# A change to a kernel

A Trainium2 kernel in Tile. Each change is traced through the code before it is run; then its result is given, and at the end why.

## The inputs

From the reference program:

~~~python
D_MODEL = 1024
BATCH = 1
SEQ = 1024
DEPTH = 2
RET_HEADS = 4
RET_DK = 64
RET_DV = 128
RET_CHUNK = 128
RET_THETA = 10000.0
DSA_HEADS = 8
DSA_KV_HEADS = 2
DSA_DH = 64
DSA_ROT = DSA_DH // 4
ROPE_THETA = 500000.0
IDX_HEADS = 4
IDX_DH = 64
IDX_ROT = IDX_DH // 4
TOPK_MAX = 256
Q_BLOCK = 128
GLA_HEADS = 4
GLA_DK = 64
GLA_DV = 128
GLA_RANK = 16
GLA_TAU = 16.0
GLA_CHUNK = 64
N_BRANCH = 3
RMS_EPS = 1e-6
RET_W = RET_HEADS * RET_DV
DSA_W = DSA_HEADS * DSA_DH
GLA_W = GLA_HEADS * GLA_DV
IN_WIDTH = sum(w for _, w in IN_SPLITS)
kernel_name = "hybrid_retention_dsa_gla_gated_merge"
_drawn_inputs = setup_inputs
def setup_inputs(seed: int = 0) -> dict:
    key = jax.random.key(seed)
    ks = jax.random.split(key, 16)
    D = D_MODEL
    nrm = jax.random.normal
    x = nrm(ks[0], (BATCH, SEQ, D), jnp.float32)
    c = nrm(ks[1], (BATCH, D), jnp.float32)
    positions = (jnp.arange(SEQ, dtype=jnp.int32)[None, :]
                 + jax.random.randint(ks[2], (BATCH, 1), 0, 4096, dtype=jnp.int32))
    ada_w = nrm(ks[3], (DEPTH, D, 3 * D), jnp.float32) * (0.1 * D ** -0.5)
    ada_b = nrm(ks[4], (DEPTH, 3 * D), jnp.float32) * 0.02
    pre_norm = 1.0 + 0.05 * nrm(ks[5], (DEPTH, D), jnp.float32)
    post_norm = 1.0 + 0.05 * nrm(ks[6], (DEPTH, D), jnp.float32)
    w_in = nrm(ks[7], (DEPTH, D, IN_WIDTH), jnp.float32) * (D ** -0.5)
    gla_w_lr = nrm(ks[8], (DEPTH, GLA_RANK, GLA_HEADS * GLA_DK), jnp.float32) * (GLA_RANK ** -0.5)
    gla_b_lr = 0.1 * nrm(ks[9], (DEPTH, GLA_HEADS * GLA_DK), jnp.float32)
    w_br_ret = nrm(ks[10], (DEPTH, RET_W, D), jnp.float32) * (RET_W ** -0.5)
    w_br_dsa = nrm(ks[11], (DEPTH, DSA_W, D), jnp.float32) * (DSA_W ** -0.5)
    w_br_gla = nrm(ks[12], (DEPTH, GLA_W, D), jnp.float32) * (GLA_W ** -0.5)
    w_out = nrm(ks[13], (DEPTH, D, D), jnp.float32) * (D ** -0.5)
    return {"x": x, "c": c, "positions": positions, "ada_w": ada_w, "ada_b": ada_b,
            "pre_norm": pre_norm, "post_norm": post_norm, "w_in": w_in,
            "gla_w_lr": gla_w_lr, "gla_b_lr": gla_b_lr, "w_br_ret": w_br_ret,
            "w_br_dsa": w_br_dsa, "w_br_gla": w_br_gla, "w_out": w_out}
def setup_inputs(seed=0):
    import zlib
    import numpy as np
    out = dict(_drawn_inputs(seed))
    spreads = {}
    factors = {'pre_norm': 5.45,
     'post_norm': 8.0,
     'gla_w_lr': 7.748,
     'gla_b_lr': 49.143,
     'w_br_dsa': 5.296}
    for name, (base, spread) in spreads.items():
        noise = np.random.default_rng([zlib.crc32(name.encode()), seed]).standard_normal(out[name].shape)
        drawn = base * np.exp(spread * noise) if base else spread * noise
        out[name] = __import__('jax').numpy.asarray(drawn.astype(out[name].dtype))
    for name, factor in factors.items():
        out[name] = (out[name] * factor).astype(out[name].dtype)
    return out
~~~

## The kernel

This version passes the check below. Parts that the changes do not touch are left out, as marked.

~~~python
import math
from contextlib import ExitStack
import concourse.bass as bass
import concourse.tile as tile
from concourse import mybir
from concourse._compat import with_exitstack
FT = mybir.dt.float32
FR = mybir.dt.float32r
BF = mybir.dt.bfloat16
U8 = mybir.dt.uint8
I32 = mybir.dt.int32
AF = mybir.ActivationFunctionType
OP = mybir.AluOpType
S = 1024
TOPK = 256
D = 1024
NB = 8
DEPTH = 2
# ... lines 19 to 21 left out
C_DQ, C_DK, C_DG = 1536, 2048, 2304
C_IQ, C_GQ, C_GK, C_GV, C_GG, C_GA, C_MG = 2816, 3140, 3396, 3652, 4164, 4676, 4692
# ... lines 24 to 59 left out
def tile_trunk(ctx: ExitStack, tc: tile.TileContext, x, c, positions, ada_w, ada_b, pre_norm, post_norm,
               w_in, gla_w_lr, gla_b_lr, w_br_ret, w_br_dsa, w_br_gla, w_out, kconst, kmask, out, dbg=None,
               depth=DEPTH):
    nc = tc.nc
    V, A, G, T, SY = nc.vector, nc.scalar, nc.gpsimd, nc.tensor, nc.sync
    PS = bass.MemoryType.PSUM
    def tap(name, ap):
        if dbg and name in dbg:
            SY.dma_start(dbg[name], ap)
    consts = ctx.enter_context(tc.tile_pool(name="consts", bufs=1))
    hpool = ctx.enter_context(tc.tile_pool(name="hpool", bufs=1))
    ring = ctx.enter_context(tc.tile_pool(name="ring", bufs=4))
    small = ctx.enter_context(tc.tile_pool(name="small", bufs=1))
    dram = ctx.enter_context(tc.tile_pool(name="dram", bufs=1, space=bass.MemoryType.DRAM))
    psum = ctx.enter_context(tc.tile_pool(name="psum", bufs=1, space=PS))
# ... lines 75 to 81 stand in the diff
        return psum.tile([128, 512], FT, tag="sc", bufs=2, name="sc")
    kc = consts.tile([128, K_END], FT, name="kc")
    SY.dma_start(kc, kconst)
    km = consts.tile([128, 512], U8, name="km")
    ident = kc[:, K_ID:K_ID + 128]
    negh = consts.tile([128, 32], FT, name="negh")
# ... lines 88 to 93 left out
    cau_inv = consts.tile([128, 128], FT, name="cau_inv")
    V.tensor_scalar(cau_inv, kc[:, K_CAU:K_CAU + 128], INVIS, None, op0=OP.mult)
    sn = consts.tile([128, NB, 40], FT, name="sn")
    nsn = consts.tile([128, NB, 40], FT, name="nsn")
    cs = consts.tile([128, NB, 40], FT, name="cs")
    hTh = hpool.tile([128, 8, S], FR, name="hTh")
# ... lines 100 to 110 stand in the diff
    V.tensor_copy(km, kmf)
    pi = p0.tile([128, NB], I32, name="pi")
    SY.dma_start(pi, positions.rearrange("o (b p) -> p (o b)", p=128), allow_slow_non_contiguous=True)
    pf = p0.tile([128, NB], FT, name="pf")
    V.tensor_copy(pf, pi)
    ang = p0.tile([128, NB, 40], FT, name="ang")
    V.tensor_tensor(out=ang, in0=pf[:, :, None].to_broadcast([128, NB, 40]),
                    in1=kc[:, None, K_FR:K_FR + 40].to_broadcast([128, NB, 40]), op=OP.mult)
    kk = p0.tile([128, NB, 40], FT, name="kk")
    V.tensor_scalar(kk, ang, 1.0 / TWO_PI, None, op0=OP.mult)
    V.tensor_scalar(kk, kk, MAGIC, None, op0=OP.add)
    V.tensor_scalar(kk, kk, MAGIC, None, op0=OP.subtract)
# ... lines 123 to 125 left out
    A.activation(sn, ang, AF.Sin)
    A.activation(ang, ang, AF.Abs)
    A.activation(cs, ang, AF.Sin, bias=halfpi, scale=-1.0)
    V.tensor_scalar(nsn, sn, -1.0, None, op0=OP.mult)
    tap("sn", sn)
# ... lines 131 to 175 stand in the diff
        return got
    def mm3(ps, ah, al, bh, bl, start, stop):
        T.matmul(ps, ah, bh, start=start, stop=False)
        T.matmul(ps, ah, bl, start=False, stop=False)
        T.matmul(ps, al, bh, start=False, stop=stop)
# ... lines 181 to 197 stand in the diff
    def make_h(pl, b, xt, rA, rS):
        ht = pl.tile([128, D], FT, tag="hht", bufs=1, name="hht")
        ss = pl.tile([128, 1], FT, tag="hss", bufs=2, name="hss")
        A.activation(ht, xt, AF.Square, accum_out=ss)
        rr = pl.tile([128, 1], FT, tag="hrr", bufs=2, name="hrr")
        rsq(rr, ss, 1, 1.0 / D, EPS)
        V.scalar_tensor_tensor(ht, xt, rr, rA, op0=OP.mult, op1=OP.mult)
        G.tensor_add(ht, ht, rS)
        tap(f"h{b}", ht)
        for hf in range(2):
            ps = tpp()
            for k in range(4):
                T.transpose(ps[:, blk(k)], ht[:, blk(hf * 4 + k)], ident)
            ks = slice(hf * 4, hf * 4 + 4)
            pv = ps.rearrange("p (k n) -> p k n", k=4)
            A.copy(hTh[:, ks, blk(b)], pv)
            V.tensor_sub(hTl[:, ks, blk(b)], pv, hTh[:, ks, blk(b)].bitcast(FT))
    def load_row(pl, l, i, tag):
        t = pl.tile([128, D], FT, tag=tag, bufs=1, name=tag)
# ... lines 217 to 223 stand in the diff
        G.tensor_mul(t[:, :, 1, :], X[:, :, 0:8], tb(sn))
# ... lines 225 to 239 stand in the diff
            T.transpose(ps[:, blk(s)], wn[:, blk(s)], ident)
# ... lines 241 to 299 stand in the diff
            ps3 = tpp()
            for a in range(2):
# ... lines 302 to 322 stand in the diff
                n = min(512, N - c0)
                for h in range(4):
# ... lines 325 to 331 stand in the diff
                        V.scalar_tensor_tensor(w[:, c0:c0 + n], r[:, :n], wh, w[:, c0:c0 + n],
                                               op0=OP.mult, op1=OP.add)
# ... lines 334 to 359 stand in the diff
                V.tensor_tensor(out=rb[:, :, 1, :], in0=pv[:, :, 0, :],
                                in1=sn[:, p, None, 0:32].to_broadcast([128, 4, 32]), op=OP.mult)
                G.tensor_add(ra, ra, rb)
                rf = ra.rearrange("p h a d -> p (h a d)")
                ps2 = tpp()
                T.transpose(ps2[:, 0:128], rf[:, 0:128], ident)
                T.transpose(ps2[:, 128:256], rf[:, 128:256], ident)
                A.copy(qT[:, blk(p)], ps2[:, 0:128])
                A.copy(kT[:, blk(p)], ps2[:, 128:256])
                for s in range(2):
                    V.tensor_scalar(kd[:, p, s * 64:(s + 1) * 64], rf[:, 128 + s * 64:192 + s * 64],
                                    kc[:, K_TE + 2 * g + s:K_TE + 2 * g + s + 1], None, op0=OP.mult)
            wv = wload(wl, [(C_RV + g * 256, 256)])
# ... lines 373 to 378 stand in the diff
                for s in range(2):
                    T.matmul(sp[s][:, 0:128], kT[s * 64:(s + 1) * 64, blk(p)], qT[s * 64:(s + 1) * 64, blk(p)],
                             start=True, stop=True)
                at = pr.tile([128, 256], FT, tag="at", bufs=2, name="at")
# ... lines 383 to 392 stand in the diff
                        T.matmul(op[s][:, 0:128], qd[s * 64:(s + 1) * 64, :], st[s * 64:(s + 1) * 64, :],
                                 start=False, stop=True)
                if p < NB - 1:
                    kv = scp()
                    for s in range(2):
                        T.matmul(kv[s * 64:(s + 1) * 64, 0:128], kd[:, p, s * 64:(s + 1) * 64], vo[:, p, blk(s)],
                                 start=True, stop=True)
                    sn_ = pr.tile([128, 128], FT, tag="st", bufs=2, name="st")
                    if p == 0:
                        V.tensor_copy(sn_, kv[:, 0:128])
                    else:
# ... lines 404 to 448 stand in the diff
                T.matmul(ps, wlr[:, blk(g)], aT[:, hs], start=True, stop=True)
                V.tensor_scalar(mn[:, hs], ps, blr[:, g:g + 1], 0.0, op0=OP.add, op1=OP.min)
                A.activation(ab[:, hs], ps, AF.Abs, bias=blr[:, g:g + 1])
            A.activation(ab, ab, AF.Exp, scale=-1.0)
            A.activation(ab, ab, AF.Ln, bias=1.0)
            V.tensor_sub(mn, mn, ab)
# ... lines 455 to 476 stand in the diff
                qs = slice(o0, o0 + 256)
                bq = bc[:, qs]
                X = pg.tile([128, 6, 256], FT, tag="X", bufs=1, name="X")
                for n, h in enumerate(LEVELS):
                    e = pg.tile([128, 256], FT, tag="e", bufs=2, name="e")
# ... lines 482 to 493 left out
                kd = pg.tile([128, 256], FT, tag="kd", bufs=2, name="kd")
# ... lines 495 to 499 left out
                for p2 in range(2):
                    p = qq * 2 + p2
                    pb = slice(p2 * 128, (p2 + 1) * 128)
# ... lines 503 to 524 left out
                    for s in range(2):
# ... lines 526 to 530 left out
                                     Xb.rearrange("p (n a h) -> p n a h", a=2, h=h)[:, :, 1, :], start=True, stop=True)
                        T.matmul(sp[:, 384:512], kT[rs, p * 128:(p + 1) * 128], qT[rs, p * 128:(p + 1) * 128],
                                 start=True, stop=True)
                        for n, h in enumerate(LEVELS):
                            hh = lambda ap: ap.rearrange("p (n h) -> p n h", h=h)
# ... lines 536 to 542 stand in the diff
                        for c in range(2):
                            if sts[c] is None:
# ... lines 545 to 565 stand in the diff
        kth = pd.tile([128, 2, S], FR, name="kth")
        ktl = pd.tile([128, 2, S], FR, name="ktl")
        v2 = pd.tile([128, NB, 2, 2, 64], FR, name="v2")
        den = pd.tile([128, NB, 8], FT, name="den")
        pe = pool(f"pe{l}")
        wk = wload(wl, [(C_DK, 256)])
        for p in range(NB):
# ... lines 573 to 576 left out
            pv = ps[:, 128:256].rearrange("p (h d) -> p h d", h=2)
            A.copy(v2[:, p, :, 0, :], pv)
            V.tensor_sub(v2[:, p, :, 1, :], pv, v2[:, p, :, 0, :].bitcast(FT))
            hl = pe.tile([128, 2, 2, 2, 64], FT, tag="khl", bufs=2, name="khl")
# ... lines 581 to 588 left out
            A.copy(ktl[:, :, blk(p)], ps2[:, 256:512].rearrange("p (n k) -> p n k", n=2))
        for cq in range(2):
            wq = wload(wl, [(C_DQ + cq * 256, 256)])
            for p in range(NB):
                ps = nat(wq, p, 256)
# ... lines 594 to 609 stand in the diff
            for _ in range(TOPK // 8):
                V.max(m8, w)
                V.match_replace(w, m8, w, TAKEN)
            V.tensor_scalar(w, w, TAKEN, NEG, op0=OP.not_equal, op1=OP.mult)
        def attend(i):
            N = (i + 1) * 128
            qn = qo[:, i, :].rearrange("p (h d) -> p h d", d=64)
            hl = pb.tile([128, 8, 2, 64], FT, tag="qhl", bufs=1, name="qhl")
            A.copy(hl[:, :, 0, :].bitcast(FR), qn)
            G.tensor_sub(hl[:, :, 1, :], qn, hl[:, :, 0, :])
            qs_ = pb.tile([128, 8, 128], FR, tag="qs", bufs=1, name="qs")
            for n in range(2):
                ps = tpp()
                for g in range(4):
# ... lines 624 to 630 stand in the diff
                    mx = pb.tile([128, 4], FT, tag="mx", bufs=4, name="mx")
                    nch = (N + 511) // 512
                    for c in range(nch):
                        w = min(512, N - c * 512)
                        ks = slice(c * 512, c * 512 + w)
# ... lines 636 to 659 left out
                A.copy(ot, O)
                on = tpp()
                for g in range(4):
                    T.matmul(on[:, g * 64:(g + 1) * 64], ot[:, blk(g)], kc[:, K_SEL:K_SEL + 64], start=True, stop=True)
                rd = pb.tile([128, 4], FT, tag="rd", bufs=2, name="rd")
# ... lines 665 to 690 stand in the diff
        yh, yl = [], []
        for k in range(8):
# ... lines 693 to 714 stand in the diff
        pw = pool(f"pw{l}")
        last = l == depth - 1
        rG = load_row(pw, l, 2, "rG")
        if not last:
            rA, rS = load_row(pw, l + 1, 1, "rA"), load_row(pw, l + 1, 0, "rS")
        for hf in range(2):
            if hf:
                yh, yl = [], []
                for k in range(8):
                    a = py.tile([128, 512], FR, tag="yh", bufs=8, name="yh")
                    b = py.tile([128, 512], FR, tag="yl", bufs=8, name="yl")
# ... lines 726 to 728 left out
                    yl.append(b)
            y2 = pw.tile([128, 4, D], FT, tag="y2", bufs=1, name="y2")
            ss = pw.tile([128, 4, 4], FT, tag="yss", bufs=2, name="yss")
            for ct_ in range(4):
                w = wload(w_out[l], [(ct_ * 256, 256)])
# ... lines 734 to 741 stand in the diff
                    sq = pw.tile([128, 256], BF, tag="ysq", bufs=1, name="ysq")
                    A.activation(sq, ps[:, :256], AF.Square, accum_out=ss[:, p, ct_:ct_ + 1])
                    if ct_ == 3:
                        b = hf * 4 + p
# ... lines 746 to 748 left out
                        xt = pw.tile([128, D], FT, tag="xt", bufs=2, name="xt")
# ... lines 750 to 761 left out
def kernel(**inputs):
# ... lines 763 to 769 left out
    for name, a in data:
        arrays[f"in_{name}"] = a
        args.append(nc.dram_tensor(f"in_{name}", a.shape, mybir.dt.from_np(a.dtype), kind="ExternalInput").ap())
    args.append(nc.dram_tensor("out_0", (1, S, D), FT, kind="ExternalOutput").ap())
# ... lines 774 to 777 left out
~~~

## The check

Each version is built for the chip and then run in the instruction-level simulator with its race detector on. The run must end, and the outputs must be finite and agree with the reference within bounds. A version can fail by a data race, a semaphore race, a deadlock, NaN or inf, wrong values, a read of memory that it has not written, or a refusal by the build. The simulator fills memory that was never written with NaN and refuses most reads of bytes that still belong to an earlier tile. Tile gives a tile its slot at its first write; tiles of one tag take their slots in the order in which the code first writes them, while other ready work may be reordered; a deadlock over slots is found when the kernel is built. The race detector takes semaphore waits and drains, with what follows from them, as order. Queue order serves between TensorE's matmuls and transposes, except in the row-tile case below; on another engine it does not order a compute instruction's write after an earlier compute instruction's read, whatever the distance. It also counts as data races, when nothing orders them, two engines on one PSUM bank and 32-partition quadrant, reads included; two matmuls from different row tiles of one tiling mode into one bank and quadrant; and two Pool instructions in which different Q7 cores both read or both write the same 16 partitions, the cores being counted from each operand's start partition. A wait on an engine's compute instruction covers its earlier compute instructions. Most reads of SBUF or PSUM bytes last written under another tensor's name are refused, padding included.

## Change 1, to the kernel above

~~~diff
--- before.py
+++ after.py
@@ -75,7 +75,9 @@
     def pool(name, bufs=1, side=None):
         return tc.alloc_tile_pool(name=name, bufs=bufs, side=side, reuse_waits="tile")
     def acc():
-        return psum.tile([128, 512], FT, tag="acc", bufs=4, name="acc")
+        return psum.tile([128, 512], FT, tag="acc", bufs=3, name="acc")
+    def otp():
+        return psum.tile([128, 512], FT, tag="o", bufs=1, name="o")
     def tpp():
         return psum.tile([128, 512], FT, tag="tp", bufs=2, name="tp")
     def scp():
@@ -100,11 +102,15 @@
     hTl = hpool.tile([128, 8, S], FR, name="hTl")
     yscr = dram.tile([2, 8, 128, S], FT, name="yscr")
     xscr = dram.tile([NB, 128, D], FT, name="xscr")
+    mscr = dram.tile([8, 128, S], FT, name="mscr")
     gscr = dram.tile([NB, 128, 512], FT, name="gscr")
     rows = dram.tile([DEPTH, 3, D], FT, name="rows")
     def rsq(dst, ssq, n, mul, eps):
         G.tensor_scalar(dst, ssq, mul, eps, op0=OP.mult, op1=OP.add)
         G.tensor_tensor(out=dst, in0=dst, in1=negh[:, :n], op=OP.pow)
+    ones = consts.tile([128, 128], FT, name="ones")
+    V.memset(ones, 1.0)
+    th = consts.tile([128, 8], FT, name="th")
     p0 = pool("p0")
     kmf = p0.tile([128, 512], FT, name="kmf")
     SY.dma_start(kmf, kmask)
@@ -131,45 +137,54 @@
     tap("cs", cs)
     ct = p0.tile([128, 8], FT, name="ct")
     SY.dma_start(ct, c.rearrange("o (k p) -> p (o k)", p=128), allow_slow_non_contiguous=True)
-    th = p0.tile([128, 8], FT, name="th")
     A.activation(th, ct, AF.Tanh, scale=0.5)
     V.scalar_tensor_tensor(th, th, 1.0, ct, op0=OP.add, op1=OP.mult)
     V.tensor_scalar(th, th, 0.5, None, op0=OP.mult)
     def row_of(ap):
         return bass.AP(tensor=ap.tensor, offset=ap.offset, ap=[[0, 128], [1, D]])
-    for l in range(depth):
-        for part in (1, 0, 2):
-            ps = (acc(), acc())
-            for k in range(8):
-                aw = p0.tile([128, D], FT, name="aw", bufs=6)
-                SY.dma_start(aw, ada_w[l, k * 128:(k + 1) * 128, part * D:(part + 1) * D])
-                for hf in range(2):
-                    T.matmul(ps[hf], th[:, k:k + 1].to_broadcast([128, 128]), aw[:, hf * 512:(hf + 1) * 512],
-                             start=k == 0, stop=k == 7)
-            br = p0.tile([128, D], FT, name="br", bufs=2)
-            SY.dma_start(br, row_of(ada_b[l, part * D:(part + 1) * D]))
-            gn = p0.tile([128, D], FT, name="gn", bufs=2)
-            if part:
-                SY.dma_start(gn, row_of((pre_norm if part == 1 else post_norm)[l]))
-            for hf in range(2):
-                s = slice(hf * 512, (hf + 1) * 512)
-                V.scalar_tensor_tensor(br[:, s], ps[hf], 1.0 if part == 1 else 0.0, br[:, s], op0=OP.add, op1=OP.add)
-            if part:
-                V.tensor_mul(br, br, gn)
-            SY.dma_start(rows[l, part:part + 1, :], br[0:1, :])
-    p0.release()
-    def wload(src, segs, nk=8, pl=None, width=256):
-        pl = pl or ring
+    rA = p0.tile([128, D], FT, name="rA")
+    rS = p0.tile([128, D], FT, name="rS")
+    bA = p0.tile([128, D], FT, name="bA")
+    bS = p0.tile([128, D], FT, name="bS")
+    gA = p0.tile([128, D], FT, name="gA")
+    aS = p0.tile([128, D], FT, name="aS")
+    pA = (acc(), acc())
+    for k in range(8):
+        aw = p0.tile([128, 2 * D], FT, name="aw", bufs=3)
+        SY.dma_start(aw, ada_w[0, k * 128:(k + 1) * 128, 0:2 * D])
+        for hf in range(2):
+            T.matmul(pA[hf], th[:, k:k + 1].to_broadcast([128, 128]), aw[:, D + hf * 512:D + (hf + 1) * 512],
+                     start=k == 0, stop=k == 7)
+        if k:
+            V.scalar_tensor_tensor(aS, aw[:, 0:D], th[:, k:k + 1], aS, op0=OP.mult, op1=OP.add)
+        else:
+            V.tensor_scalar(aS, aw[:, 0:D], th[:, 0:1], None, op0=OP.mult)
+    SY.dma_start(bA, row_of(ada_b[0, D:2 * D]))
+    SY.dma_start(gA, row_of(pre_norm[0]))
+    SY.dma_start(bS, row_of(ada_b[0, 0:D]))
+    for hf in range(2):
+        s = slice(hf * 512, (hf + 1) * 512)
+        V.scalar_tensor_tensor(rA[:, s], pA[hf], 1.0, bA[:, s], op0=OP.add, op1=OP.add)
+        pS = tpp()
+        T.matmul(pS, ones, aS[:, s], start=True, stop=True)
+        V.tensor_add(rS[:, s], pS, bS[:, s])
+    V.tensor_mul(rA, rA, gA)
+    def wload(src, segs, nk=8, keep=None):
+        width = 256 if keep is None else sum(n for _, n in segs)
         got = []
-        for q in range(nk // 4):
-            raw = pl.tile([128, 4, width], FT, tag="raw", bufs=3, name="raw")
+        for q in range(nk // 2):
+            raw = ring.tile([128, 2, 256], FT, tag="raw", bufs=3, name="raw")
             off = 0
             for c0, n in segs:
                 SY.dma_start(raw[:, :, off:off + n],
-                             src[q * 512:(q + 1) * 512, c0:c0 + n].rearrange("(k p) n -> p k n", p=128))
+                             src[q * 256:(q + 1) * 256, c0:c0 + n].rearrange("(k p) n -> p k n", p=128))
                 off += n
-            hi = pl.tile([128, 4, width], FR, tag="whi", bufs=4, name="whi")
-            lo = pl.tile([128, 4, width], FR, tag="wlo", bufs=4, name="wlo")
+            if keep is None:
+                hi = ring.tile([128, 2, 256], FR, tag="whi", bufs=6, name="whi")
+                lo = ring.tile([128, 2, 256], FR, tag="wlo", bufs=6, name="wlo")
+            else:
+                hi = keep.tile([128, 2, width], FR, name=f"khi{q}")
+                lo = keep.tile([128, 2, width], FR, name=f"klo{q}")
             A.copy(hi[:, :, :off], raw[:, :, :off])
             G.tensor_sub(lo[:, :, :off], raw[:, :, :off], hi[:, :, :off].bitcast(FT))
             got.append((hi, lo))
@@ -181,17 +196,17 @@
     def nat(w, p, n):
         ps = acc()
         for k in range(8):
-            hi, lo = w[k // 4]
+            hi, lo = w[k // 2]
             mm3(ps[:, :n], hTh[:, k, p * 128:(p + 1) * 128], hTl[:, k, p * 128:(p + 1) * 128],
-                hi[:, k % 4, :n], lo[:, k % 4, :n], k == 0, k == 7)
+                hi[:, k % 2, :n], lo[:, k % 2, :n], k == 0, k == 7)
         return ps
-    def trans(w, cb):
-        ps = (acc(), acc())
+    def trans(w, cb, hf):
+        ps = acc()
+        cs_ = slice(cb * 128, (cb + 1) * 128)
+        hs = slice(hf * 512, (hf + 1) * 512)
         for k in range(8):
-            hi, lo = w[k // 4]
-            for hf in range(2):
-                mm3(ps[hf], hi[:, k % 4, cb * 128:(cb + 1) * 128], lo[:, k % 4, cb * 128:(cb + 1) * 128],
-                    hTh[:, k, hf * 512:(hf + 1) * 512], hTl[:, k, hf * 512:(hf + 1) * 512], k == 0, k == 7)
+            hi, lo = w[k // 2]
+            mm3(ps, hi[:, k % 2, cs_], lo[:, k % 2, cs_], hTh[:, k, hs], hTl[:, k, hs], k == 0, k == 7)
         return ps
     def blk(p):
         return slice(p * 128, (p + 1) * 128)
@@ -217,7 +232,7 @@
         SY.dma_start(t, row_of(rows[l, i, :]))
         return t
     def rope16(pl, X, nh, b):
-        t = pl.tile([128, 8, 2, 8], FT, tag="rt16", bufs=2, name="rt16")[:, :nh]
+        t = pl.tile([128, 4, 2, 8], FT, tag="rt16", bufs=2, name="rt16")[:, :nh]
         def tb(tab):
             return tab[:, b, None, 32:40].to_broadcast([128, nh, 8])
         G.tensor_mul(t[:, :, 0, :], X[:, :, 8:16], tb(nsn))
@@ -225,15 +240,6 @@
         G.tensor_mul(X[:, :, 0:8], X[:, :, 0:8], tb(cs))
         G.tensor_mul(X[:, :, 8:16], X[:, :, 8:16], tb(cs))
         G.tensor_add(X[:, :, 0:16], X[:, :, 0:16], t.rearrange("p h a b -> p h (a b)"))
-    def gate_part(pl, w, brh, brl, kb0, p, o2, r2):
-        ps = nat(w, p, 256)
-        t = pl.tile([128, 256], FT, tag="gt", bufs=2, name="gt")
-        A.activation(t, ps[:, :256], AF.Tanh, scale=0.5)
-        V.scalar_tensor_tensor(t, t, 1.0, ps[:, :256], op0=OP.add, op1=OP.mult)
-        for s in range(2):
-            V.scalar_tensor_tensor(t[:, blk(s)], o2[:, blk(s)], r2[:, s:s + 1], t[:, blk(s)],
-                                   op0=OP.mult, op1=OP.mult)
-        to_br(t, brh, brl, kb0, p)
     def to_br(wn, brh, brl, kb0, p):
         ps = tpp()
         for s in range(2):
@@ -241,59 +247,85 @@
         pv = ps[:, :256].rearrange("p (k n) -> p k n", k=2)
         A.copy(brh[:, kb0:kb0 + 2, blk(p)], pv)
         V.tensor_sub(brl[:, kb0:kb0 + 2, blk(p)], pv, brh[:, kb0:kb0 + 2, blk(p)].bitcast(FT))
-    def merge(pl, l, i, wbr, brh, brl, sink, nt=4):
+    def gates(pl, wG, cb, hf):
+        gp = trans(wG, cb, hf)
+        t = pl.tile([128, 512], FT, tag="mt", bufs=4, name="mt")
+        A.activation(t, gp, AF.Tanh, scale=0.5)
+        return t
+    def branch(wB, cb, hf, brh, brl):
+        zp = acc()
+        cs_ = slice(cb * 128, (cb + 1) * 128)
+        hs = slice(hf * 512, (hf + 1) * 512)
+        for k in range(4):
+            hi, lo = wB[k // 2]
+            mm3(zp, hi[:, k % 2, cs_], lo[:, k % 2, cs_], brh[:, k, hs], brl[:, k, hs], k == 0, k == 3)
+        return zp
+    def merge(pl, l, i, wbr, brh, brl, dst):
         for dp in range(4):
             wG = wload(w_in[l], [(C_MG + i * D + dp * 256, 256)])
-            wB = wload(wbr[l], [(dp * 256, 256)], nk=4)[0]
+            wB = wload(wbr[l], [(dp * 256, 256)], nk=4)
+            ts = [gates(pl, wG, cb, hf) for cb in range(2) for hf in range(2)]
             for cb in range(2):
-                gp = trans(wG, cb)
-                ts = []
                 for hf in range(2):
-                    t = pl.tile([128, 512], FT, tag="mt", bufs=nt, name="mt")
-                    A.activation(t, gp[hf], AF.Tanh, scale=0.5)
-                    ts.append(t)
-                zp = (acc(), acc())
-                cs_ = slice(cb * 128, (cb + 1) * 128)
-                for k in range(4):
-                    for hf in range(2):
-                        hs = slice(hf * 512, (hf + 1) * 512)
-                        mm3(zp[hf], wB[0][:, k, cs_], wB[1][:, k, cs_], brh[:, k, hs], brl[:, k, hs], k == 0, k == 3)
-                for hf in range(2):
-                    sink(dp * 2 + cb, hf, ts[hf], zp[hf])
-    def spill(pl, i):
-        def f(d, hf, t, z):
-            u = pl.tile([128, 512], FT, tag="mu", bufs=4, name="mu")
-            V.scalar_tensor_tensor(u, t, 1.0, z, op0=OP.add, op1=OP.mult)
-            SY.dma_start(yscr[i, d, :, hf * 512:(hf + 1) * 512], u)
-        return f
-    ph = pool("ph")
-    rA, rS = load_row(ph, 0, 1, "rA"), load_row(ph, 0, 0, "rS")
+                    z = branch(wB, cb, hf, brh, brl)
+                    u = pl.tile([128, 512], FT, tag="mu", bufs=2, name="mu")
+                    V.scalar_tensor_tensor(u, ts[cb * 2 + hf], 1.0, z, op0=OP.add, op1=OP.mult)
+                    SY.dma_start(dst[dp * 2 + cb, :, hf * 512:(hf + 1) * 512], u)
+    def cond_row(pl, l, part):
+        gain = {1: pre_norm, 2: post_norm}.get(part)
+        for cg in range(4):
+            c0 = part * D + cg * 256
+            a_ = pl.tile([128, 256], FT, tag="ca", bufs=2, name="ca")
+            for q in range(4):
+                raw = pl.tile([128, 2, 256], FT, tag="craw", bufs=2, name="craw")
+                SY.dma_start(raw, ada_w[l, q * 256:(q + 1) * 256, c0:c0 + 256].rearrange("(k p) n -> p k n", p=128))
+                for j in range(2):
+                    t_ = th[:, q * 2 + j:q * 2 + j + 1]
+                    if q or j:
+                        V.scalar_tensor_tensor(a_, raw[:, j, :], t_, a_, op0=OP.mult, op1=OP.add)
+                    else:
+                        V.tensor_scalar(a_, raw[:, j, :], t_, None, op0=OP.mult)
+            ps = tpp()
+            T.matmul(ps[0:1, 0:256], ones[:, 0:1], a_, start=True, stop=True)
+            b_ = pl.tile([1, 256], FT, tag="cb", bufs=2, name="cb")
+            SY.dma_start(b_, ada_b[l:l + 1, c0:c0 + 256])
+            V.scalar_tensor_tensor(b_, ps[0:1, 0:256], 1.0 if part == 1 else 0.0, b_, op0=OP.add, op1=OP.add)
+            if part:
+                g_ = pl.tile([1, 256], FT, tag="cg", bufs=2, name="cg")
+                SY.dma_start(g_, gain[l:l + 1, cg * 256:(cg + 1) * 256])
+                V.tensor_mul(b_, b_, g_)
+            SY.dma_start(rows[l, part:part + 1, cg * 256:(cg + 1) * 256], b_)
     for b in range(NB):
-        xt = ph.tile([128, D], FT, tag="xt", bufs=3, name="xt")
+        xt = p0.tile([128, D], FT, tag="xt", bufs=3, name="xt")
         SY.dma_start(xt, x[0, b * 128:(b + 1) * 128, :])
-        make_h(ph, b, xt, rA, rS)
-    ph.release()
+        make_h(p0, b, xt, rA, rS)
+    p0.release()
     for l in range(depth):
         wl = w_in[l]
         ga = small.tile([128, NB, 16], FT, name="ga")
         psc = pool(f"psc{l}")
         mk = [cau_bf[:, 128:256], cau_bf] + [psc.tile([128, (i + 1) * 128], FT, name=f"mk{i}") for i in range(2, NB)]
-        pk = pool(f"pk{l}")
+        pk = pool(f"pk{l}", side="right")
         ksh = pk.tile([128, S], FR, name="ksh")
         ksl = pk.tile([128, S], FR, name="ksl")
         qst = pk.tile([128, NB - 2, 4, 128], FR, name="qst")
         wts = pk.tile([128, NB, 4], FT, name="wts")
-        pi_ = pool(f"pi{l}")
-        wK = wload(wl, [(C_IQ + 256, 68), (C_GA, 16)])
-        for p in range(NB):
+        pr = pool(f"pr{l}")
+        rset = []
+        for g in range(2):
+            rset.append((pr.tile([128, S], FT, name=f"qT{g}"), pr.tile([128, S], FT, name=f"kT{g}"),
+                         pr.tile([128, NB, 128], FT, name=f"kd{g}"), pr.tile([128, NB, 256], FT, name=f"vo{g}")))
+        wK = wload(wl, [(C_IQ + 256, 68), (C_GA, 16)], keep=pk)
+        wQ = wload(wl, [(C_IQ, 256)])
+        def idx_k(p):
             ps = nat(wK, p, 84)
-            n_ = pi_.tile([128, 84], FT, tag="in", bufs=2, name="in")
+            n_ = pk.tile([128, 84], FT, tag="in", bufs=2, name="in")
             A.copy(n_, ps[:, :84])
             X = n_[:, 0:64].rearrange("p (h d) -> p h d", d=64)
-            rope16(pi_, X, 1, p)
+            rope16(pk, X, 1, p)
             V.tensor_scalar(wts[:, p, :], n_[:, 64:68], 0.0625, None, op0=OP.mult)
             V.tensor_copy(ga[:, p, :], n_[:, 68:84])
-            h2 = pi_.tile([128, 2, 2, 64], FT, tag="ih2", bufs=2, name="ih2")
+            h2 = pk.tile([128, 2, 2, 64], FT, tag="ih2", bufs=1, name="ih2")
             kb_ = X.to_broadcast([128, 2, 64])
             V.tensor_copy(h2[:, 0].bitcast(FR), kb_)
             V.tensor_sub(h2[:, 1], kb_, h2[:, 0])
@@ -302,21 +334,20 @@
                 T.transpose(ps3[:, blk(a)], h2[:, a].rearrange("p a d -> p (a d)"), ident)
             A.copy(ksh[:, blk(p)], ps3[:, 0:128])
             A.copy(ksl[:, blk(p)], ps3[:, 128:256])
-        wQ = wload(wl, [(C_IQ, 256)])
-        for p in range(2, NB):
+        def idx_q(p):
             ps = nat(wQ, p, 256)
-            n_ = pi_.tile([128, 256], FT, tag="iq", bufs=2, name="iq")
+            n_ = pk.tile([128, 256], FT, tag="iq", bufs=2, name="iq")
             A.copy(n_, ps[:, :256])
             X = n_.rearrange("p (h d) -> p h d", d=64)
-            rope16(pi_, X, 4, p)
-            hl = pi_.tile([128, 4, 2, 64], FT, tag="ihl", bufs=2, name="ihl")
+            rope16(pk, X, 4, p)
+            hl = pk.tile([128, 4, 2, 64], FT, tag="ihl", bufs=1, name="ihl")
             V.tensor_copy(hl[:, :, 0, :].bitcast(FR), X)
             V.tensor_sub(hl[:, :, 1, :], X, hl[:, :, 0, :])
             ps2 = tpp()
             for h in range(4):
                 T.transpose(ps2[:, blk(h)], hl[:, h].rearrange("p a d -> p (a d)"), ident)
             A.copy(qst[:, p - 2], ps2.rearrange("p (h n) -> p h n", h=4))
-        for i in range(2, NB):
+        def idx_scores(i):
             w = mk[i]
             N = (i + 1) * 128
             for c0 in range(0, N, 512):
@@ -325,7 +356,7 @@
                     ps = scp()
                     T.matmul(ps[:, :n], qst[:, i - 2, h], ksh[:, c0:c0 + n], start=True, stop=False)
                     T.matmul(ps[:, :n], qst[:, i - 2, h], ksl[:, c0:c0 + n], start=False, stop=True)
-                    r = pi_.tile([128, 512], FT, tag="tr", bufs=2, name="tr")
+                    r = pk.tile([128, 512], FT, tag="tr", bufs=2, name="tr")
                     A.activation(r[:, :n], ps[:, :n], AF.Relu)
                     wh = wts[:, i, h:h + 1]
                     if h:
@@ -334,26 +365,30 @@
                     else:
                         V.tensor_scalar(w[:, c0:c0 + n], r[:, :n], wh, None, op0=OP.mult)
             V.tensor_add(w[:, N - 128:N], w[:, N - 128:N], cau_inv)
-        pi_.release()
+        for p in range(4):
+            idx_k(p)
+        for p in range(2, 4):
+            idx_q(p)
+        for p in range(4, NB):
+            idx_k(p)
+        for p in range(4, NB):
+            idx_q(p)
+        for i in range(2, NB):
+            idx_scores(i)
         pk.release()
-        br = pool(f"brr{l}")
+        br = pool(f"brr{l}", side="right")
         brh = br.tile([128, 4, S], FR, name="brh")
         brl = br.tile([128, 4, S], FR, name="brl")
-        pr = pool(f"pr{l}")
-        for g in range(2):
-            qT = pr.tile([128, S], FT, tag="qT", name="qT")
-            kT = pr.tile([128, S], FT, tag="kT", name="kT")
-            kd = pr.tile([128, NB, 128], FT, tag="kd", name="kd")
-            vo = pr.tile([128, NB, 256], FT, tag="vo", name="vo")
-            ssq = pr.tile([128, NB, 2], FT, tag="ssq", name="ssq")
-            rr = pr.tile([128, NB, 2], FT, tag="rr", name="rr")
+        def ret_proj(g):
+            qT, kT, kd, vo = rset[g]
             wq = wload(wl, [(C_RQ + g * 128, 128), (C_RK + g * 128, 128)])
             for p in range(NB):
                 ps = nat(wq, p, 256)
                 pv = ps[:, :256].rearrange("p (h a d) -> p h a d", h=4, a=2)
                 ra = pr.tile([128, 4, 2, 32], FT, tag="ra", bufs=2, name="ra")
                 rb = pr.tile([128, 4, 2, 32], FT, tag="rb", bufs=2, name="rb")
-                V.tensor_tensor(out=ra.rearrange("p h a d -> p (h a) d"), in0=ps[:, :256].rearrange("p (x d) -> p x d", d=32),
+                V.tensor_tensor(out=ra.rearrange("p h a d -> p (h a) d"),
+                                in0=ps[:, :256].rearrange("p (x d) -> p x d", d=32),
                                 in1=cs[:, p, None, 0:32].to_broadcast([128, 8, 32]), op=OP.mult)
                 V.tensor_tensor(out=rb[:, :, 0, :], in0=pv[:, :, 1, :],
                                 in1=nsn[:, p, None, 0:32].to_broadcast([128, 4, 32]), op=OP.mult)
@@ -373,6 +408,10 @@
             for p in range(NB):
                 ps = nat(wv, p, 256)
                 A.copy(vo[:, p, :], ps[:, :256])
+        def ret_scan(g):
+            qT, kT, kd, vo = rset[g]
+            ssq = pr.tile([128, NB, 2], FT, name=f"ssq{g}")
+            rr = pr.tile([128, NB, 2], FT, name=f"rr{g}")
             st = None
             for p in range(NB):
                 sp = (scp(), scp())
@@ -383,10 +422,10 @@
                 for s in range(2):
                     V.tensor_mul(at[:, blk(s)], sp[s][:, 0:128],
                                  kc[:, K_DEC + (2 * g + s) * 128:K_DEC + (2 * g + s + 1) * 128])
-                qd = pr.tile([128, 128], FT, tag="qd", bufs=2, name="qd")
                 if p:
+                    qd = pr.tile([128, 128], FT, tag="qd", bufs=2, name="qd")
                     G.tensor_mul(qd, qT[:, blk(p)], kc[:, K_QD + g * 128:K_QD + (g + 1) * 128])
-                op = (tpp(), tpp())
+                op = (otp(), tpp())
                 for s in range(2):
                     T.matmul(op[s][:, 0:128], at[:, blk(s)], vo[:, p, blk(s)], start=True, stop=p == 0)
                     if p:
@@ -404,45 +443,59 @@
                         V.scalar_tensor_tensor(sn_, st, kc[:, K_CD + g:K_CD + g + 1], kv[:, 0:128],
                                                op0=OP.mult, op1=OP.add)
                     st = sn_
-                sq = pr.tile([128, 128], FT, tag="sq", bufs=2, name="sq")
+                sq = pr.tile([128, 128], BF, tag="sq", bufs=1, name="sq")
                 for s in range(2):
                     A.activation(sq, op[s][:, 0:128], AF.Square, accum_out=ssq[:, p, s:s + 1])
                 for s in range(2):
                     A.copy(vo[:, p, blk(s)], op[s][:, 0:128])
                 rsq(rr[:, p, :], ssq[:, p, :], 2, 4.0 / 128, 4 * EPS)
+            return rr
+        def head_gate(pl, wg, p, o2, r2, dst):
+            ps = nat(wg, p, 256)
+            t = pl.tile([128, 256], FT, tag="gt", bufs=2, name="gt")
+            A.activation(t, ps[:, :256], AF.Tanh, scale=0.5)
+            V.scalar_tensor_tensor(t, t, 1.0, ps[:, :256], op0=OP.add, op1=OP.mult)
+            dst = t if dst is None else dst
+            for s in range(2):
+                V.scalar_tensor_tensor(dst[:, blk(s)], o2[:, blk(s)], r2[:, s:s + 1], t[:, blk(s)],
+                                       op0=OP.mult, op1=OP.mult)
+            return dst
+        def ret_gate(g, rr):
+            vo = rset[g][3]
             wg = wload(wl, [(C_RG + g * 256, 256)])
             for p in range(NB):
-                gate_part(pr, wg, brh, brl, 2 * g, p, vo[:, p, :], rr[:, p, :])
+                to_br(head_gate(pr, wg, p, vo[:, p, :], rr[:, p, :], None), brh, brl, 2 * g, p)
+        ret_proj(0)
+        r0 = ret_scan(0)
+        ret_proj(1)
+        r1 = ret_scan(1)
+        ret_gate(0, r0)
+        ret_gate(1, r1)
         tap("ret", brh.bitcast(FT))
         pr.release()
-        pm = pool(f"pm{l}")
-        merge(pm, l, 0, w_br_ret, brh, brl, spill(pm, 0))
-        pm.release()
-        br.release()
-        br = pool(f"brg{l}")
-        brh = br.tile([128, 4, S], FR, name="brh")
-        brl = br.tile([128, 4, S], FR, name="brl")
+        pv = [pool(f"pva{l}"), None]
         pg = pool(f"pg{l}")
-        wlr = pg.tile([16, 256], FT, name="wlr")
-        SY.dma_start(wlr, gla_w_lr[l])
-        blr = pg.tile([128, 2], FT, name="blr")
-        SY.dma_start(blr, gla_b_lr[l].rearrange("(g p) -> p g", p=128), allow_slow_non_contiguous=True)
-        ats = [pg.tile([128, 2, 128], FT, name=f"ats{i}") for i in range(2)]
-        for a_ in ats:
-            V.memset(a_, 0.0)
-        for g in range(2):
-            aT = pg.tile([16, S], FT, tag="vo", name="aT")
+        p1 = pg
+        def gla_proj(g, pl):
+            aT = pv[g].tile([16, S], FT, tag="vo", name="aT")
             for hf in range(2):
                 ps = tpp()
                 for p in range(4):
                     T.transpose(ps[0:16, blk(p)], ga[:, hf * 4 + p, :], ident)
                 A.copy(aT[:, hf * 512:(hf + 1) * 512], ps[0:16, :])
+            bc = pl.tile([128, S], FT, tag="bc", name="bc")
+            mn = pl.tile([128, S], FT, tag="qT", name="mn")
+            ab = pl.tile([128, S], FT, tag="kT", name="ab")
+            if g == 0:
+                wlr = pg.tile([16, 256], FT, name="wlr")
+                SY.dma_start(wlr, gla_w_lr[l])
+                blr = pg.tile([128, 2], FT, name="blr")
+                SY.dma_start(blr, gla_b_lr[l].rearrange("(g p) -> p g", p=128), allow_slow_non_contiguous=True)
+                gl_.extend((wlr, blr))
+            wlr, blr = gl_
             one = pg.tile([128, S], BF, tag="X", name="one")
             V.memset(one, 1.0)
             V.memset(one.rearrange("p (c t) -> p c t", t=64)[:, :, 0:1], 0.0)
-            bc = pg.tile([128, S], FT, tag="bc", name="bc")
-            mn = pg.tile([128, S], FT, tag="qT", name="mn")
-            ab = pg.tile([128, S], FT, tag="kT", name="ab")
             for hf in range(2):
                 hs = slice(hf * 512, (hf + 1) * 512)
                 ps = scp()
@@ -455,22 +508,25 @@
             V.tensor_tensor_scan(bc, one, mn, 0.0, op0=OP.mult, op1=OP.add)
             tap(f"bc{g}", bc)
             b3 = bc.rearrange("p (c t) -> p c t", t=64)
-            qT = pg.tile([128, S], FT, tag="qT", name="qT")
-            kT = pg.tile([128, S], FT, tag="kT", name="kT")
-            vo = pg.tile([128, NB, 256], FT, tag="vo", name="vo")
-            ssq = pg.tile([128, NB, 2], FT, tag="ssq", name="ssq")
-            rr = pg.tile([128, NB, 2], FT, tag="rr", name="rr")
-            eb = pg.tile([128, 16], FT, tag="eb", name="eb")
+            qT = pl.tile([128, S], FT, tag="qT", name="qT")
+            kT = pl.tile([128, S], FT, tag="kT", name="kT")
+            vo = pv[g].tile([128, NB, 256], FT, tag="vo", name="vo")
+            eb = pl.tile([128, 16], FT, tag="eb", name="eb")
             A.activation(eb, b3[:, :, 63], AF.Exp, scale=1.0 / 16)
             wq = wload(wl, [(C_GQ + g * 128, 128), (C_GK + g * 128, 128)])
             for cb, dst, sc_ in ((0, qT, 0.125), (1, kT, 1.0)):
-                pp = trans(wq, cb)
                 for hf in range(2):
-                    A.activation(dst[:, hf * 512:(hf + 1) * 512], pp[hf], AF.Copy, scale=sc_)
+                    A.activation(dst[:, hf * 512:(hf + 1) * 512], trans(wq, cb, hf), AF.Copy, scale=sc_)
             wv = wload(wl, [(C_GV + g * 256, 256)])
             for p in range(NB):
                 ps = nat(wv, p, 256)
                 A.copy(vo[:, p, :], ps[:, :256])
+            return bc, qT, kT, vo, eb
+        def gla_scan(g, got):
+            bc, qT, kT, vo, eb = got
+            b3 = bc.rearrange("p (c t) -> p c t", t=64)
+            ssq = pg.tile([128, NB, 2], FT, name=f"gssq{g}")
+            rr = pg.tile([128, NB, 2], FT, name=f"grr{g}")
             st = None
             for qq in range(4):
                 o0 = qq * 256
@@ -536,7 +592,7 @@
                             V.copy_predicated(at[:, s, :].rearrange("p (n a h) -> p n a h", a=2, h=h)[:, :, 1, :],
                                               hh(km[:, n * 64:(n + 1) * 64]), hh(sp[:, n * 64:(n + 1) * 64]))
                         V.copy_predicated(at[:, s, :], km[:, 384:512], sp[:, 384:512])
-                    op = (tpp(), tpp())
+                    op = (otp(), tpp())
                     for s in range(2):
                         rs = slice(s * 64, (s + 1) * 64)
                         T.matmul(op[s][:, 0:128], at[:, s, :], vo[:, p, blk(s)], start=True, stop=True)
@@ -545,21 +601,62 @@
                                 continue
                             T.matmul(op[s][c * 64:(c + 1) * 64, 0:128], qe[rs, p2 * 128 + c * 64:p2 * 128 + (c + 1) * 64],
                                      sts[c][rs, :], start=False, stop=True, skip_group_check=True)
-                    sq = pg.tile([128, 128], FT, tag="sq", bufs=2, name="sq")
+                    sq = pg.tile([128, 128], BF, tag="sq", bufs=1, name="sq")
                     for s in range(2):
                         A.activation(sq, op[s][:, 0:128], AF.Square, accum_out=ssq[:, p, s:s + 1])
                     for s in range(2):
                         A.copy(vo[:, p, blk(s)], op[s][:, 0:128])
                     rsq(rr[:, p, :], ssq[:, p, :], 2, 4.0 / 128, 4 * EPS)
+            return rr
+        def gla_gate(g, vo, rr):
             wg = wload(wl, [(C_GG + g * 256, 256)])
             for p in range(NB):
-                gate_part(pg, wg, brh, brl, 2 * g, p, vo[:, p, :], rr[:, p, :])
-        tap("gla", brh.bitcast(FT))
-        pg.release()
-        pm = pool(f"pn{l}")
-        merge(pm, l, 2, w_br_gla, brh, brl, spill(pm, 1))
+                head_gate(pg, wg, p, vo[:, p, :], rr[:, p, :], vo[:, p, :])
+        gl_ = []
+        ats = [pg.tile([128, 2, 128], FT, name=f"ats{i}") for i in range(2)]
+        for a_ in ats:
+            V.memset(a_, 0.0)
+        got0 = gla_proj(0, pg)
+        g0 = gla_scan(0, got0)
+        pm = pool(f"pm{l}", side="right")
+        merge(pm, l, 0, w_br_ret, brh, brl, yscr[0])
         pm.release()
         br.release()
+        pv[1] = pool(f"pvb{l}", side="right")
+        p1 = pool(f"p1{l}", side="right")
+        got1 = gla_proj(1, p1)
+        g1 = gla_scan(1, got1)
+        gla_gate(0, got0[3], g0)
+        for cq in range(2):
+            wg = wload(wl, [(C_DG + cq * 256, 256)])
+            for p in range(NB):
+                ps = nat(wg, p, 256)
+                t = p1.tile([128, 256], FT, tag="dgt", bufs=2, name="dgt")
+                A.activation(t, ps[:, :256], AF.Tanh, scale=0.5)
+                V.scalar_tensor_tensor(t, t, 1.0, ps[:, :256], op0=OP.add, op1=OP.mult)
+                SY.dma_start(gscr[p, :, cq * 256:(cq + 1) * 256], t)
+        gla_gate(1, got1[3], g1)
+        pg.release()
+        p1.release()
+        br = pool(f"brg{l}")
+        brh = br.tile([128, 4, S], FR, name="brh")
+        brl = br.tile([128, 4, S], FR, name="brl")
+        for g in range(2):
+            for p in range(NB):
+                to_br((got0, got1)[g][3][:, p, :], brh, brl, 2 * g, p)
+        tap("gla", brh.bitcast(FT))
+        pm = pool(f"pn{l}", side="right")
+        merge(pm, l, 2, w_br_gla, brh, brl, yscr[1])
+        pa = pool(f"pa{l}", side="right")
+        if l + 1 < depth:
+            cond_row(pa, l + 1, 1)
+            cond_row(pa, l + 1, 0)
+        cond_row(pa, l, 2)
+        pa.release()
+        pm.release()
+        pv[1].release()
+        br.release()
+        pv[0].release()
         po = pool(f"po{l}", side="right")
         qo = po.tile([128, NB, 512], FT, name="qo")
         pd = pool(f"pd{l}")
@@ -594,16 +691,9 @@
                 X = qo[:, p, cq * 256:(cq + 1) * 256]
                 A.copy(X, ps[:, :256])
                 rope16(pe, X.rearrange("p (h d) -> p h d", d=64), 4, p)
-        for cq in range(2):
-            wg = wload(wl, [(C_DG + cq * 256, 256)])
-            for p in range(NB):
-                ps = nat(wg, p, 256)
-                t = pe.tile([128, 256], FT, tag="gt", bufs=2, name="gt")
-                A.activation(t, ps[:, :256], AF.Tanh, scale=0.5)
-                V.scalar_tensor_tensor(t, t, 1.0, ps[:, :256], op0=OP.add, op1=OP.mult)
-                SY.dma_start(gscr[p, :, cq * 256:(cq + 1) * 256], t)
         pe.release()
         pb = pool(f"pb{l}")
+        pt = pool(f"pt{l}", side="right")
         def topk(i):
             w = mk[i]
             m8 = psc.tile([128, 8], FT, tag="m8", bufs=2, name="m8")
@@ -624,7 +714,7 @@
                     T.transpose(ps[:, blk(g)], hl[:, n * 4 + g].rearrange("p a d -> p (a d)"), ident)
                 A.copy(qs_[:, n * 4:n * 4 + 4, :], ps.rearrange("p (h n) -> p h n", h=4))
             for n in range(2):
-                O = acc()
+                O = otp()
                 for g in range(4):
                     h = n * 4 + g
                     P = pb.tile([128, S], FT, tag="P", bufs=3, name="P")
@@ -665,26 +755,31 @@
                 V.reciprocal(rd, den[:, i, n * 4:n * 4 + 4])
                 V.tensor_tensor(out=qn[:, n * 4:n * 4 + 4, :], in0=on[:, :256].rearrange("p (h d) -> p h d", d=64),
                                 in1=rd[:, :, None].to_broadcast([128, 4, 64]), op=OP.mult)
+            gt = pb.tile([128, 512], FT, tag="gt", bufs=2, name="gt")
+            SY.dma_start(gt, gscr[i])
+            G.tensor_mul(qo[:, i, :], qo[:, i, :], gt)
+        for i in range(2, NB):
+            topk(i)
         for i in range(NB):
-            if i >= 2:
-                topk(i)
             attend(i)
+        for dp in range(4):
+            wG = wload(wl, [(C_MG + D + dp * 256, 256)])
+            for hf in range(2):
+                for cb in range(2):
+                    t = gates(pt, wG, cb, hf)
+                    SY.dma_start(mscr[dp * 2 + cb, :, hf * 512:(hf + 1) * 512], t)
         tap("att", qo)
+        pt.release()
         pb.release()
         pd.release()
         psc.release()
         br = pool(f"brd{l}")
         brh = br.tile([128, 4, S], FR, name="brh")
         brl = br.tile([128, 4, S], FR, name="brl")
-        pz = pool(f"pz{l}")
         for p in range(NB):
-            gt = pz.tile([128, 512], FT, tag="gt", bufs=3, name="gt")
-            SY.dma_start(gt, gscr[p])
-            V.tensor_mul(gt, gt, qo[:, p, :])
             for cq in range(2):
-                to_br(gt[:, cq * 256:(cq + 1) * 256], brh, brl, 2 * cq, p)
+                to_br(qo[:, p, cq * 256:(cq + 1) * 256], brh, brl, 2 * cq, p)
         tap("dsa", brh.bitcast(FT))
-        pz.release()
         po.release()
         py = pool(f"py{l}", side="right")
         yT = py.tile([128, 8, 512], FT, name="yT")
@@ -693,22 +788,27 @@
             yh.append(py.tile([128, 512], FR, tag="yh", bufs=8, name="yh"))
             yl.append(py.tile([128, 512], FR, tag="yl", bufs=8, name="yl"))
         pm = pool(f"pq{l}")
-        def final(d, hf, t, z):
+        for hf in range(2):
             hs = slice(hf * 512, (hf + 1) * 512)
-            u = []
-            for i in range(2):
-                ut = pm.tile([128, 512], FT, tag=f"ul{i}", bufs=1, name=f"ul{i}")
-                SY.dma_start(ut, yscr[i, d, :, hs])
-                u.append(ut)
-            G.tensor_add(u[0], u[0], u[1])
-            V.scalar_tensor_tensor(t, t, 1.0, z, op0=OP.add, op1=OP.mult)
-            if hf:
-                G.tensor_add(yT[:, d, :], t, u[0])
-            else:
-                G.tensor_add(t, t, u[0])
-                A.copy(yh[d], t)
-                V.tensor_sub(yl[d], t, yh[d].bitcast(FT))
-        merge(pm, l, 1, w_br_dsa, brh, brl, final, nt=2)
+            for dp in range(4):
+                wB = wload(w_br_dsa[l], [(dp * 256, 256)], nk=4)
+                for cb in range(2):
+                    d = dp * 2 + cb
+                    u = []
+                    for i in range(3):
+                        ut = pm.tile([128, 512], FT, tag=f"ul{i}", bufs=3, name=f"ul{i}")
+                        SY.dma_start(ut, (mscr if i == 2 else yscr[i])[d, :, hs])
+                        u.append(ut)
+                    t = u[2]
+                    G.tensor_add(u[0], u[0], u[1])
+                    z = branch(wB, cb, hf, brh, brl)
+                    V.scalar_tensor_tensor(t, t, 1.0, z, op0=OP.add, op1=OP.mult)
+                    if hf:
+                        G.tensor_add(yT[:, d, :], t, u[0])
+                    else:
+                        G.tensor_add(t, t, u[0])
+                        A.copy(yh[d], t)
+                        V.tensor_sub(yl[d], t, yh[d].bitcast(FT))
         tap("yT", yT)
         pm.release()
         br.release()
@@ -734,8 +834,8 @@
                 for p in range(4):
                     ps = acc()
                     for k in range(8):
-                        hi, lo = w[k // 4]
-                        mm3(ps[:, :256], yh[k][:, blk(p)], yl[k][:, blk(p)], hi[:, k % 4, :], lo[:, k % 4, :],
+                        hi, lo = w[k // 2]
+                        mm3(ps[:, :256], yh[k][:, blk(p)], yl[k][:, blk(p)], hi[:, k % 2, :], lo[:, k % 2, :],
                             k == 0, k == 7)
                     dst = y2[:, p, ct_ * 256:(ct_ + 1) * 256]
                     V.tensor_copy(dst, ps[:, :256])
~~~

### Trace

1. Hunks in order.
   - PSUM: `acc` goes from 4 slots to 3; new `otp`, tag `o`, 1 slot.
   - New `mscr` (DRAM), `ones`, `th` in `consts`.
   - Prologue: only layer 0's shift and scale rows are made, in `p0` (`aS`, `rA`, `rS`); `wload` pieces are [128, 2, 256], `whi`/`wlo` 6 slots, `keep` option.
   - `nat`, `trans`: `k // 2`, one half per call. `rope16` tile has 4 heads.
   - `gates`, `branch`, `merge(…, dst)` replace `merge` with a sink and `spill`; `cond_row` is new; `head_gate` with `to_br` replaces `gate_part`.
   - Indexer functions `idx_*`; `pk` on the right, `pr` on the left beside it.
   - Retention and GLA split into proj, scan and gate; `vo` of GLA in pools `pva`, `pvb`; `sq` BF.
   - `gscr` written earlier; all `topk` before all `attend`; DSA gates go to `mscr`; final merge loops `hf` outermost.
   - `w_out` uses `k // 2`.

2. PSUM: 3 + 1 + 2 (`tp`) + 2 (`sc`) = 8 banks of 2 KiB per partition, all 8 of the chip. The fit is exact.

3. Does any code hold more `acc` tiles than 3? The prologue holds two (`pA`). `trans` and `nat` hold one until the activation or vector read. `branch` holds one until its `scalar_tensor_tensor`. `O` moved to `otp`, where the head group n=1 waits for `A.copy(ot, O)` of n=0, which comes earlier in the code. In `ret_scan`, `op = (otp(), tpp())`: `op[0]` of p=1 waits for the `A.copy(vo…, op[0]…)` of p=0, also earlier. No tile waits on a later one.

4. Ring slots. A full `wload` takes 4 `whi` and 4 `wlo`; six exist. In `merge`, `wG` (4) plus `wB` (nk=4, two pieces) make 6, exactly enough. At dp=1 the new `wG` waits for the reads of the old one in the four `gates`, which need no later weight. `wK` and `wQ` are live together in the indexer: `wK` sits in `pk` as `khi0..3`, so the ring holds only `wQ`'s 4. `ret_proj(0)`'s `wq` takes 2 free slots and then waits for `idx_q(7)`, earlier in the code. `raw` has 3 slots, each released after one copy and one subtract. No slot cycle arises.

5. Index arithmetic of the halves. Piece q loads rows q*256 to q*256+255 as `(k p)`, so k-block 5 is piece 2, inner 1: `w[5 // 2]`, `5 % 2`. The same holds in `branch` for k=0..3 with two pieces, and in the `w_out` loop. For `keep`, width is 68+16=84, `off` ends at 84, and `nat(wK, p, 84)` reads `hi[:, k % 2, :84]`: all written.

6. Prologue values. Block k of `aw` has columns 0:D (shift) and D:2D (scale). `aS` is set at k=0 by `tensor_scalar`, then accumulated with `th[:, k:k+1]`. `T.matmul(pS, ones, aS[:, s])` sums over the 128 partitions and broadcasts; adding `bS` gives the shift. `rA` = (`pA` + 1 + `bA`)·`gA`, the earlier formula. `ones` is fp32 and is memset before use. `th` moved to `consts`, so it outlives `p0` for `cond_row`.

7. `cond_row`. For q=3, j=1 the rows are 896..1023 and `t_` is `th[:, 7:8]`: correct. Output `ps[0:1, 0:256]` has lhsT `ones[:, 0:1]`, M=1, `start=True`. The Trainium skill's PSUM page says such a matmul clears the bank's bits on the written quadrant and sets those of its columns on the whole quadrant, so stale bits could matter only to a later group without `first_mm`; the printed groups on `tp` tiles start with `start=True`. Bias and gain are added and multiplied on one partition; only one vector input is PSUM, which is legal.

8. Are `rows` complete before they are read? In layer 0, `cond_row(pa, 1, 1)`, `cond_row(pa, 1, 0)` and `cond_row(pa, 0, 2)` run; `pw` reads `rows[0,2]`, `rows[1,1]`, `rows[1,0]`. In layer 1, `l + 1 < depth` is false, `rows[1,2]` is made, and `last` skips the others. Four 256-column writes cover each 1024 row. Closed.

9. Pool order by side. Left: psc, pr; pr out; pva, pg; pg out; brg in and out; pva out; pd, pe; pe out; pb; then pb, pd, psc out; brd; pq in and out; brd out; pw. Right: pk in and out; brr, pm; pm out, brr out; pvb, p1; p1 out; pm, pa; pa, pm, pvb out; po, pt; pt out; po out; py. Each release takes the top of its own side.

10. Lifetimes across those releases. `got0[3]` lives in `pva` and `got1[3]` in `pvb`; both outlast `pg.release()` and `p1.release()`, and are read by `to_br` before `pv[1].release()`. `rr` of both GLA groups is in `pg`, used by `gla_gate` before its release. `brh` of retention stays on the right until its `merge`. `rset` tiles are read by `ret_gate` before `pr.release()`. `qo` stays in `po` until `to_br`.

11. Python names. `pv` is a list at loop level, and the later `pv = ps[:, 128:256]…` rebinds it after `pv[0].release()`; in `ret_proj`, `to_br` and `make_h` it is local. `gl_ = []` precedes the first `gla_proj`; group 1 reads the two tiles that group 0 put there. `c` in `gla_scan` is now local. Lines 503 to 524 are left out; `b3`, `eb`, `bc`, `qT`, `kT`, `vo` are all rebuilt or unpacked in `gla_scan`.

12. Shared tags in GLA. `aT` and `vo` share tag `vo` in `pv[g]`; `aT` is read by two matmuls before `vo` is first written. `one` of group 1 (tag `X`) comes after group 0's scan. `head_gate` with `dst` = `vo[:, p, :]` is in place elementwise, same address in and out.

13. `sq` as BF with `accum_out` into fp32 `ssq`: the skill's activation-table page says the accumulator adds fp32 results, so the sums keep precision, and `ysq` already has that form.

14. Moved gate and top-k. `gscr[i]` is written for both `cq` under `p1` before `attend(i)` loads `gt`; the tracker sees the DRAM tile. `qo[:, i, :]` is written for both n before `G.tensor_mul`. All Pool operands start at partition 0. `mk[i]` is scored, then thresholded by `topk(i)`, then read by `attend(i)`.

15. Final merge. For hf=0 `yh[d]` and `yl[d]` are filled, for hf=1 `yT[:, d, :]`. `mscr`, `yscr[0]`, `yscr[1]` have all 8 blocks and both halves written. The value is (tanh+1)·z plus the other two, as before; `C_MG + D` is the DSA block.

16. Space at the tightest visible point, `psc` + `pk` + `pr`, bytes per partition.
   - `pk`: 8192 + 12288 + 128 + 5376 + 704 (`in`, padded) + 2048 + 1024 + 2048 + 4096 + 512 = 36416.
   - `pr`: 40960 + 2048·3 (`ra`, `rb`, `at`) + 1024·2 + 256 + 2048 + 256 = 51712.
   - `psc`: 16896 + 64 = 16960.
   - hTh, hTl 65536; ring 30720; `ga` 512; visible `consts` without `kc` 5536.
   The sum is 207392, against about 208 KiB = 212992; 5600 remain. `kc` holds about 1134 columns by its visible uses (4536), leaving about 1 KiB for the left-out constants, of which `cau_bf` takes 512 if bf16. `K_END` and lines 88 to 93 are left out, so the total cannot be closed; on visible sizes it fits. In the GLA stage with `merge`, `pg`'s left-out tiles prevent a total.

17. Nothing found gives a race, stale read or wrong value. The riskiest new access is the long-lived `vo` in `pva`/`pvb`, read by `to_br` after `pg` and `p1` are gone; it closes at `pv[1].release()` and `pv[0].release()`, both later. The residual risk is a refusal for space in step 16. The forecast is a pass.

Verdict before the run: it passes the check (chance of passing: 75 in 100).

### Result

The version passed the check.

## Why change 1 passed

A near version deadlocked:

~~~text
DeadlockException: Deadlock detected!
Tile whi_449 (needed by I-451, InstTensorCopy from kernel.py::183) is waiting for a slot of tag 'whi' (without tag= or offset=, a tile's tag is its name) of pool 'ring' (bufs=6); all of that tag's slots are held by whi_410, whi_417, whi_424, whi_431, whi_437, whi_443.
Tile raw_1314 (needed by I-1315, InstDMACopy from kernel.py::178) is waiting for a slot of tag 'raw' (without tag= or offset=, a tile's tag is its name) of pool 'ring' (bufs=3); all of that tag's slots are held by raw_1307, raw_447, raw_453.
[cut]
~~~

From that version to this one (the hunks that bear on the fault; 3 others are left out):

~~~diff
--- before.py
+++ after.py
@@ -170,8 +170,9 @@
         V.tensor_add(rS[:, s], pS, bS[:, s])
     V.tensor_mul(rA, rA, gA)
-    def wload(src, segs, nk=8, width=256):
+    def wload(src, segs, nk=8, keep=None):
+        width = 256 if keep is None else sum(n for _, n in segs)
         got = []
         for q in range(nk // 2):
-            raw = ring.tile([128, 2, width], FT, tag="raw", bufs=3, name="raw")
+            raw = ring.tile([128, 2, 256], FT, tag="raw", bufs=3, name="raw")
             off = 0
             for c0, n in segs:
@@ -179,6 +180,10 @@
                              src[q * 256:(q + 1) * 256, c0:c0 + n].rearrange("(k p) n -> p k n", p=128))
                 off += n
-            hi = ring.tile([128, 2, width], FR, tag="whi", bufs=6, name="whi")
-            lo = ring.tile([128, 2, width], FR, tag="wlo", bufs=6, name="wlo")
+            if keep is None:
+                hi = ring.tile([128, 2, 256], FR, tag="whi", bufs=6, name="whi")
+                lo = ring.tile([128, 2, 256], FR, tag="wlo", bufs=6, name="wlo")
+            else:
+                hi = keep.tile([128, 2, width], FR, name=f"khi{q}")
+                lo = keep.tile([128, 2, width], FR, name=f"klo{q}")
             A.copy(hi[:, :, :off], raw[:, :, :off])
             G.tensor_sub(lo[:, :, :off], raw[:, :, :off], hi[:, :, :off].bitcast(FT))
@@ -311,5 +316,5 @@
             rset.append((pr.tile([128, S], FT, name=f"qT{g}"), pr.tile([128, S], FT, name=f"kT{g}"),
                          pr.tile([128, NB, 128], FT, name=f"kd{g}"), pr.tile([128, NB, 256], FT, name=f"vo{g}")))
-        wK = wload(wl, [(C_IQ + 256, 68), (C_GA, 16)])
+        wK = wload(wl, [(C_IQ + 256, 68), (C_GA, 16)], keep=pk)
         wQ = wload(wl, [(C_IQ, 256)])
         def idx_k(p):
~~~

The easiest place to break is the indexer. `wK` and `wQ` must both be whole there, because the code runs `idx_k(0..3)`, `idx_q(2..3)`, `idx_k(4..7)`, `idx_q(4..7)`. With `nk=8`, each of these two loads makes four pieces, and the tag `whi` of `ring` has six slots. `wK = wload(wl, [(C_IQ + 256, 68), (C_GA, 16)], keep=pk)` puts the pieces of `wK` in `pk` as `khi0` to `khi3` and `klo0` to `klo3`, so the ring holds only the four of `wQ`.

The near version lacked `keep`: 4 + 4 = 8 pieces for 6 slots. In its message six tiles hold all the `whi` slots. By their order `whi_410`, `whi_417`, `whi_424`, `whi_431` are likely `wK`, and `whi_437`, `whi_443` the first half of `wQ`. `whi_449`, likely its third piece, waits for `wK` to be freed. That needs the matmuls of `idx_k(7)`. They likely cannot get past `idx_q(2)`, because both take `acc` and `rt16` tiles, which are first written in code order, and `idx_q(2)` needs the whole of `wQ`. `raw_447` and `raw_453` are then likely stuck behind the missing `whi` slots, so `raw_1314` waits too.

The rule, one tag sharing `bufs` slots, comes from the code and the message. Against the version before change 1, the one-buffer `ih2` and `ihl` and the four-head `rt16` save 3584 bytes per partition, part of the 5376 that the kept pieces take in `pk`.

On a chip. No chip run of this version is shown, and a pass in the simulator leaves that open.

The trace in hindsight. The forecast was right. Step 4 decided it: it noted that `wK` and `wQ` are live together, that `wK` sits in `pk`, and that the ring then holds four pieces against six slots. The recount agrees: 8 PSUM banks, 36416 bytes for `pk`, 51712 for `pr`, 207392 for the visible sizes without `kc`. Step 16 rested on left-out lines and a guess about `cau_bf` and the size of `kc`; the pass settles that the kernel fits. Steps 7, 11 and 14 rested partly on left-out lines. Step 17 ranked the lifetime of `vo` as riskiest; the near run shows the ring as the place that actually broke.

To carry over. When a reordering interleaves the users of two weight sets loaded through one ring tag, add up the pieces of both against `bufs`, and check whether freeing the first set needs an instruction that stands behind a user of the second.
